# A change to a kernel

A Trainium2 kernel in raw Bass. Each change is traced through the code before it is run; then its result is given, and at the end why.

## The inputs

From the reference program:

~~~python
D_MODEL = 1024
BATCH = 1
SEQ = 256
DEPTH = 2
CTX_LEN = 256
GRID_W = 64
EPS = 1e-6
MLA_HEADS = 4
MLA_Q_RANK = 256
MLA_KV_RANK = 128
MLA_NOPE = 64
MLA_ROPE = 32
MLA_V = 64
ROPE_BASE = 10000.0
Q_BLOCK = 128
NA_HEADS = 4
NA_DIM = 64
NA_KR = 8
NA_KC = 16
ML_HEADS = 4
ML_QK = 64
ML_V = 128
ML_CHUNK = 128
N_EXPERTS = 16
D_EXPERT = 1024
EC_FACTOR = 2
MLA_W = MLA_HEADS * MLA_V
NA_W = NA_HEADS * NA_DIM
ML_W = ML_HEADS * ML_V
IN_SIZES = (MLA_Q_RANK, MLA_KV_RANK, MLA_ROPE,
            NA_W, NA_W, NA_W,
            ML_HEADS * ML_QK, ML_HEADS * ML_QK, ML_W, ML_W, 4 * ML_HEADS,
            3 * D_MODEL)
D_IN = sum(IN_SIZES)
kernel_name = 'hybrid_mla_natten_mlstm_ecmoe_diffusion'
_drawn_inputs = setup_inputs
def setup_inputs(seed: int = 0) -> dict:
    key = jax.random.key(seed)
    ks = iter(jax.random.split(key, 32))
    nrm = lambda shape, scale: jax.random.normal(next(ks), shape, jnp.float32) * scale
    L, D = DEPTH, D_MODEL
    f_bias = jnp.linspace(3.0, 6.0, ML_HEADS)
    gate_base = jnp.concatenate([jnp.zeros(ML_HEADS), f_bias, jnp.zeros(ML_HEADS), f_bias])
    return {
        'x': nrm((BATCH, SEQ, D), 1.0),
        'c': nrm((BATCH, D), 1.0),
        'ctx': nrm((BATCH, CTX_LEN, D), 1.0),
        'c_ctx': nrm((D,), 1.0),
        'w_mod': nrm((L, D, 6 * D), 0.5 * D ** -0.5),
        'b_mod': nrm((L, 6 * D), 0.02),
        'g_pre1': 1.0 + nrm((L, D), 0.02),
        'g_post1': 1.0 + nrm((L, D), 0.02),
        'g_pre2': 1.0 + nrm((L, D), 0.02),
        'g_post2': 1.0 + nrm((L, D), 0.02),
        'w_in': nrm((L, D, D_IN), D ** -0.5),
        'g_q': 1.0 + nrm((L, MLA_Q_RANK), 0.02),
        'g_kv': 1.0 + nrm((L, MLA_KV_RANK), 0.02),
        'w_uq': nrm((L, MLA_Q_RANK, MLA_HEADS, MLA_NOPE + MLA_ROPE), MLA_Q_RANK ** -0.5),
        'w_ukv': nrm((L, MLA_KV_RANK, MLA_HEADS, MLA_NOPE + MLA_V), MLA_KV_RANK ** -0.5),
        'rpb': nrm((L, NA_HEADS, 2 * NA_KR - 1, 2 * NA_KC - 1), 0.1),
        'b_ml_gates': gate_base + nrm((L, 4 * ML_HEADS), 0.1),
        'g_ml': 1.0 + nrm((L, ML_W), 0.02),
        'w_br_mla': nrm((L, MLA_W, D), MLA_W ** -0.5),
        'w_br_na': nrm((L, NA_W, D), NA_W ** -0.5),
        'w_br_ml': nrm((L, ML_W, D), ML_W ** -0.5),
        'w_out': nrm((L, D, D), D ** -0.5),
        'w_router': nrm((L, D, N_EXPERTS), D ** -0.5),
        'w_e1': nrm((L, N_EXPERTS, D, D_EXPERT), D ** -0.5),
        'w_e3': nrm((L, N_EXPERTS, D, D_EXPERT), D ** -0.5),
        'w_e2': nrm((L, N_EXPERTS, D_EXPERT, D), D_EXPERT ** -0.5),
    }
def setup_inputs(seed=0):
    import zlib
    import numpy as np
    out = dict(_drawn_inputs(seed))
    spreads = {}
    factors = {'g_post2': 3.091, 'g_q': 7.716, 'g_kv': 2.715, 'rpb': 5.281}
    for name, (base, spread) in spreads.items():
        noise = np.random.default_rng([zlib.crc32(name.encode()), seed]).standard_normal(out[name].shape)
        drawn = base * np.exp(spread * noise) if base else spread * noise
        out[name] = jnp.asarray(drawn.astype(out[name].dtype))
    for name, factor in factors.items():
        out[name] = (out[name] * factor).astype(out[name].dtype)
    return out
~~~

## The kernel

This version passes the check below. Parts that the changes do not touch are left out, as marked.

~~~python
from contextlib import ExitStack
import numpy as np
import concourse.bass as bass
from concourse import mybir
F32 = mybir.dt.float32
ALU = mybir.AluOpType
ACT = mybir.ActivationFunctionType
AX = mybir.AxisListType
P = 128
D = 1024
KD = D // P
CTX = 256
# ... lines 13 to 25 left out
N_EXP = 16
CAP = 32
GROUP = P // CAP
# ... lines 29 to 43 left out
class Layer:
    def __init__(self, n):
# ... lines 46 to 51 left out
        self.ns = len(self.streams)
        self.units = [(kind, 2 * hp + i, t) for kind in ("mla", "na") for hp in range(HEADS // 2) for t in self.chunks
                      for i in range(2)]
        self.pairs = [(h, d) for h in range(HEADS) for d in range(2)]
# ... lines 56 to 59 left out
LAYER0 = dict(
# ... lines 61 to 69 left out
    hot_ready=16, rows_scaled=16, weighted=4, gathered=16, gt_tr=4, gt_ready=4, xs_lat=8, xs_ctx=8, silu=N_EXP,
# ... lines 71 to 73 left out
def before(name, l):
    return LAYER0[name] * l
# ... lines 76 to 113 left out
def _assign_banks():
    turn = 0
    for i, name in enumerate(FIRST_PROJECTIONS + (ORDERS[0] + ORDERS[1])[len(FIRST_PROJECTIONS):]):
        if i < len(FIRST_PROJECTIONS):
            b = (4, 7, 0, 1, 2, 3)[i]
        elif i >= len(PROJECTIONS) and name in ("mk0", "mk1"):
            b = 4 + 2 * int(name[2])
        elif i == len(PROJECTIONS):
            b = 5
        elif name[:2] in ("nq", "nk", "nv"):
# ... lines 124 to 131 left out
def pj_index(l, name):
    if l == 0 and name in FIRST_PROJECTIONS:
        return FIRST_PROJECTIONS.index(name)
    return l * len(PROJECTIONS) + ORDERS[l].index(name)
GROUPS = N_EXP // GROUP
# ... lines 137 to 153 left out
def _assign_slots():
    turn, last, count = 0, {}, {f"mix{i}": 2 for i in range(4)}
    for l in range(2):
        spare = [None] * len(ring_loads(l)) + [SPARE[l].get(j) for j in range(len(EXPERT_LOADS))]
        for name in spare:
# ... lines 159 to 162 left out
            PREVIOUS.append(last.get(slot))
            last[slot] = len(SLOT_OF)
# ... lines 165 to 171 left out
def gate_block(l, n):
    n -= 1
    return BASE[l] + ring_loads(l).index(("in", l, C_BG + n % 3 * D + n // 3 * BLK if n >= 0 else C_MO + BLK, BLK))
def order_of(n):
    return EARLY_ORDER if n < EARLY else LATE_ORDER
def product_done(l, n, name):
    return before("products", l) + 7 * n + 1 + order_of(n).index(name)
# ... lines 179 to 196 left out
def max_load(layer, u):
    return BASE[layer] + ring_loads(layer).index(("max", layer, u // 4))
# ... lines 199 to 210 left out
def expert_load(l, e, m, q):
    return BASE[l] + len(ring_loads(l)) + EXPERT_LOADS.index((e, m, q))
def backbone(nc, x, c, ctx, c_ctx, w_mod, b_mod, g_pre1, g_post1, g_pre2, g_post2, w_in, g_q, g_kv, w_uq, w_ukv,
             rpb, b_ml_gates, g_ml, w_br_mla, w_br_na, w_br_ml, w_out, w_router, w_e1, w_e3, w_e2, rope, out):
    with ExitStack() as stack:
# ... lines 216 to 218 left out
        def sem(name):
            if name not in sems:
                sems[name] = stack.enter_context(nc.semaphore(name))
            return sems[name]
        layers = [Layer(0), Layer(1)]
        X = sb("X", 4, D)
# ... lines 225 to 270 left out
        ctx_acc = X[:, 0:2, :].rearrange("p a d -> p (a d)")
# ... lines 272 to 311 left out
        hots, Srs, Sgs = ([view(20480 + 512 * b, 2, 2, P), view(19200 + 256 * b, 1, 2, P)] for b in range(3))
        mod4_acc = [view(at, 512) for at in (13312, 13824, 21504, 22912)]
        XTs = [view(8192, 4, KD, P), view(6144, 4, KD, P)]
        XSTs = [[view(8192 + 2048 * b, KD, GROUP, 64) for b in range(2)],
                [view(8192 + 1024 * b, KD, GROUP, 32) for b in range(2)]]
# ... lines 317 to 352 left out
        ps = stack.enter_context(nc.psum_tensor("ps", [P, 8, 512], F32))
# ... lines 354 to 357 left out
        spare_slots = {"held": held[:, :], **{f"mix{i}": view(SLOT * i, SLOT) for i in range(4)},
                       "ctx_rows": X[:, 0:2, :].rearrange("p a d -> p (a d)"), "mixer_consts": mixer_consts[:, 0:SLOT],
# ... lines 360 to 377 left out
        def _(sp):
            for s, src in ((1, x), (0, ctx)):
                sp.dma_start(X[:, 2 * s:2 * s + 2, :], src.rearrange("a (c p) d -> p (a c) d", p=P)).then_inc(sem("x_loaded"), 16)
# ... lines 381 to 383 left out
            def spare_free(l, name):
                if (l, name) in ((0, "ctx_rows"), (1, "xst1")):
                    sp.wait_ge(sem("choice_tr"), before("choice_tr", l) + 2)
                elif name[:3] == "mix" and name[3:].isdigit():
# ... lines 388 to 390 left out
                elif name == "held":
# ... lines 392 to 395 left out
                elif name == "ctx_rows":
                    sp.wait_ge(sem("h1_tr"), 2 * 2)
                    sp.wait_ge(sem("mod_summed"), 5)
                elif name == "mixer_consts" and l == 0:
                    sp.wait_ge(sem("mg_branch"), 24)
                elif name == "mixer_consts":
                    sp.wait_ge(sem("roped"), before("roped", l) + 1)
                    sp.wait_ge(sem("proj_ready"), pj_index(l, "v3") + 1)
                elif name == "old_rows":
# ... lines 405 to 407 left out
                elif name == "params":
                    sp.wait_ge(sem("logit_parts"), before("logit_parts", l) + 2)
                elif name == "ya0":
# ... lines 411 to 414 left out
                elif name in ("ya1", "gains"):
                    sp.wait_ge(sem("x_post1"), before("x_post1", l) + layers[l].nt)
                elif name == "yg":
                    sp.wait_ge(sem("n2_rstd"), before("n2_rstd", l) + layers[l].nt)
                    sp.wait_ge(sem("mod_summed"), 4)
                elif name == "xst1":
# ... lines 421 to 423 left out
            def load(n, dst, src):
                if isinstance(SLOT_OF[n], str):
                    spare_free(0 if n < BASE[1] else 1, SLOT_OF[n])
                elif PREVIOUS[n] is not None:
                    sp.wait_ge(used, PREVIOUS[n] + 1)
                sp.dma_start(dst, src).then_inc(landed(n), 16)
            for l in range(2):
                n_ring, n_expert = BASE[l], BASE[l] + len(ring_loads(l))
                for (kind, lw, *a), j in issue_order(l):
# ... lines 433 to 476 left out
                    elif kind == "modcols":
# ... lines 478 to 484 left out
                    elif kind == "mod":
                        load(n, w_slot(n), w_mod[lw, a[1] * P:(a[1] + 1) * P, a[0] * SLOT:(a[0] + 1) * SLOT])
                    elif kind == "in":
                        load(n, w_slot(n)[:, 0:KD * a[1]].rearrange("p (k n) -> p k n", k=KD),
                             w_in[lw, :, a[0]:a[0] + a[1]].rearrange("(k p) n -> p k n", p=P))
                    elif kind == "out":
# ... lines 491 to 497 left out
            for n_out, (s, cols) in enumerate(((0, slice(0, D)), (1, slice(0, 512)), (1, slice(512, D)))):
                sp.wait_ge(sem("x_post2"), before("x_post2", 1) + n_out + 1)
                sp.dma_start(out[0, s * P:(s + 1) * P, cols], X[:, 2 + s, cols]).then_inc(sem("out_stored"), 16)
            sp.wait_ge(sem("out_stored"), 48)
        @block.gpsimd
        def _(pool):
# ... lines 504 to 735 left out
            for l, L in enumerate(layers):
# ... lines 737 to 739 left out
                for g in range(GROUPS):
# ... lines 741 to 743 left out
                    for si in range(L.ns):
                        for c2 in range(2):
                            g_ = aff[:, c2 * L.ns + si, GROUP * g:GROUP * (g + 1)].rearrange("p (e j) -> p e j", j=1)
                            own(pool.tensor_tensor(Sgs[l][:, si, c2, :].rearrange("p (e j) -> p e j", e=GROUP),
                                                   hots[l][:, si, c2, :].rearrange("p (e j) -> p e j", e=GROUP),
                                                   g_.to_broadcast([P, GROUP, CAP]), ALU.mult))
# ... lines 750 to 762 left out
        def _(pe):
# ... lines 764 to 771 left out
            def keep_busy(n, cols):
                for _ in range(n):
                    pe.matmul(ps[:, 1, 0:cols], ident[:, :], X[:, 3, 0:cols], start=True, stop=True)
            def keep_warm(n, b):
                for _ in range(n):
                    pe.matmul(ps[:, b, 256:512], ident[:, :], X[:, 3, 0:256], start=False, stop=True, skip_group_check=True)
# ... lines 778 to 819 left out
            def mod_turn(o):
# ... lines 821 to 825 left out
                for b in range(4):
                    cols = slice(128 * b, 128 * b + 128) if g == 0 else paired(b)
# ... lines 828 to 845 left out
            def project(l, name, o, pairs, release=False):
# ... lines 847 to 851 left out
                for k, (a, b) in enumerate(pairs):
                    mm = pe.matmul(o(ps[:, PROJECTION_BANK[i], :]), a, b, start=k == 0, stop=k == len(pairs) - 1)
# ... lines 854 to 866 left out
            for l, L in enumerate(layers):
                tq = L.tq
                if l == 0:
# ... lines 870 to 875 left out
                    for k in range(KD):
                        first_mod(0, k)
                        if k in (1, 3, 4, 5):
                            first_turn((1, 3, 4, 5).index(k))
                        elif k < 6:
# ... lines 881 to 883 left out
                else:
                    def h1_turn(t):
                        for k in range(KD):
                            mm = pe.matmul(ps[:, post_bank(t) + k // 4, k % 4 * P:(k % 4 + 1) * P], X[:, t, k * P:(k + 1) * P],
# ... lines 888 to 1018 left out
                def values_ml(u):
                    h, d = L.pairs[u]
# ... lines 1021 to 1034 left out
                for u, (h, d) in enumerate(L.pairs):
# ... lines 1036 to 1059 left out
                pe.wait_ge(sem("num_used"), before("num_used", l) + len(L.pairs) * L.nt // 2)
# ... lines 1061 to 1132 left out
                def gate_matmul(n, p, k, w):
# ... lines 1134 to 1137 left out
                    A, B, C = (ps[:, b, 0:L_TOKENS[l] // 2] for b in product_banks(n))
# ... lines 1139 to 1142 left out
                    if k == 0:
                        sums, tokens = before("weight_sums", l) + 4 * n, before("token_sums", l)
                        copied, added = copied_before(l, n), added_before(l, n)
                        if name == "P1":
                            if 0 < n < EARLY:
                                pe.wait_ge(sem("gate_added"), added)
                            elif n >= EARLY + 2:
                                pe.wait_ge(sem("gate_added"), added_before(l, n - 1))
                        elif name == "P2":
                            if n and n != EARLY:
                                pe.wait_ge(sem("part_copied"), copied)
                        elif name == "P6":
# ... lines 1155 to 1157 left out
                        elif name == "P5":
# ... lines 1159 to 1161 left out
                            elif n > EARLY:
                                pe.wait_ge(sem("gate_added"), added - 2)
                        elif name == "P7":
# ... lines 1165 to 1167 left out
                        elif name == "P3":
# ... lines 1169 to 1190 left out
                for i in range(nu + 2):
# ... lines 1192 to 1201 left out
                    if i < nu:
                        if 2 <= i < nu // 2:
                            score(i)
                        elif i > 1 and i % 2 == 0:
# ... lines 1206 to 1285 left out
                def turn_rows(j):
# ... lines 1287 to 1297 left out
                    for k in range(KD):
                        if k == 4 and j == L.nt - 1:
                            pe.wait_ge(sem("x_post1"), before("x_post1", l) + j + 1)
                        mm = transpose(ps[:, b + k // 4, k % 4 * P:(k % 4 + 1) * P], X[:, t, paired(k)], P)
# ... lines 1302 to 1315 left out
                def logit_sums(js):
                    pe.wait_ge(sem("lgT_ready"), before("lgT_ready", l) + (2 if js[-1] == L.nt - 1 else 1))
                    for j in js:
                        t = L.chunks[j]
                        at = (t % 2 * L.ns + L.streams.index(t // 2)) * N_EXP
# ... lines 1321 to 1328 left out
                pe.wait_ge(sem("wo_taken"), before("wo_taken", l) + o)
                firsts, last = list(range(L.nt - 1)), [L.nt - 1]
                logit_parts(firsts)
                logit_parts(last)
                logit_sums(firsts)
                logit_sums(last)
                if l:
                    keep_clock(5, 7)
                else:
                    pe.wait_ge(sem("mod_part"), 4 * KD)
                    pe.wait_ge(sem("mod_row"), 4)
                    for j in range(4):
                        mm = pe.matmul(ps[32 * j:32 * j + 32, 6, :], pick[:, 1, :], mod4_acc[j], start=True, stop=True)
                    mm.then_inc(sem("mod_summed"), 1)
                R = N_EXP * L.ns
                pe.wait_ge(sem("choice_ready"), before("choice_ready", l) + 1)
                for c2 in range(2):
                    mm = transpose(ps[0:R, 2, c2 * P:(c2 + 1) * P],
                                   aff[:, c2 * L.ns:(c2 + 1) * L.ns, :].rearrange("p s e -> p (s e)"), P)
                mm.then_inc(sem("choice_tr"), 1)
                keep_busy(6, 512)
                pe.wait_ge(sem("choice_ready"), before("choice_ready", l) + 2)
                for c2 in range(2):
                    mm = transpose(ps[:, 3, 32 * c2:32 * c2 + R], csum[0:R, c2 * P:(c2 + 1) * P], R)
                mm.then_inc(sem("choice_tr"), 1)
                keep_busy(3, 256)
                M, NT, NW = L.M, L.NT, L.NW
                nb, NB_ = NW // P, 4 * L.ns
                def gather(g, pieces):
                    pe.wait_ge(sem("rows_scaled"), before("rows_scaled", l) + 2 * L.ns * (g + 1))
                    if g >= 2:
                        pe.wait_ge(sem("ya_added"), before("ya_added", l) + 1 + NB_ * (g - 1))
                    for b, si in pieces:
                        s = L.streams[si]
                        if l == 0 and g == 0 and s:
                            pe.wait_ge(sem("mod_row"), 5)
                        for i in range(4):
                            k = 4 * b + i
                            for c2 in range(2):
# ... lines 1368 to 1378 stand in the diff
                    for si in range(L.ns):
                        for c2 in range(2):
                            mm = transpose(ps[:, 4, (2 * si + c2) * P:(2 * si + c2 + 1) * P],
                                           Sgs[l][:, si, c2, :], P)
                    mm.then_inc(sem("gt_tr"), 1)
                def scatter(g):
                    pe.wait_ge(sem("y_taken"), before("y_taken", l) + (g + 1) * GROUP)
                    pe.wait_ge(sem("gt_ready"), before("gt_ready", l) + g + 1)
                    pe.wait_ge(sem("ya_added"), before("ya_added", l) + 1 + NB_ * g)
                    for o in range(NB_):
                        si, c2, half = o // 4, (o // 2) % 2, o % 2
                        if o >= 4:
                            pe.wait_ge(sem("ya_added"), before("ya_added", l) + NB_ * g + (o - 4 + 2))
                        pe.matmul(ps[:, 4 + o % 4, :], GTs[l][:, si, c2 * P:(c2 + 1) * P], Yg[:, si, half * 512:(half + 1) * 512],
                                  start=True, stop=True).then_inc(sem("scattered"), 1)
                def sums_into_banks(os):
                    for o in os:
                        si, c2, half = o // 4, (o // 2) % 2, o % 2
                        mm = pe.matmul(ps[:, final_bank(L, o), :], ident[:, :],
                                       Ya[:, 2 * L.streams[si] + c2, half * 512:(half + 1) * 512],
                                       start=True, stop=False, skip_group_check=True)
                def last_scatter():
                    for o in range(NB_):
                        si, c2, half = o // 4, (o // 2) % 2, o % 2
                        if o < 2:
                            pe.wait_ge(sem("y_taken"), before("y_taken", l) + N_EXP + half)
                            pe.wait_ge(sem("y_half"), 2 * l + half + 1)
                        if o == 7:
                            sums_into_banks((7,))
                        pe.matmul(ps[:, final_bank(L, o), :], GTs[l][:, si, c2 * P:(c2 + 1) * P], Yg[:, si, half * 512:(half + 1) * 512],
                                  start=False, stop=True, skip_group_check=True).then_inc(sem("scattered"), 1)
# ... lines 1410 to 1416 stand in the diff
                        w = next_slot().rearrange("p (k n) -> p k n", k=2)
                        if q == 0 and e:
                            if m == 0:
                                pe.wait_ge(sem("silu"), before("silu", l) + e)
                            else:
                                pe.wait_ge(sem("hid_ready"), before("hid_ready", l) + e)
                        for k in range(2):
                            kk = 2 * q + k
                            for j in range(NT):
                                mm = pe.matmul(ps[M * j:M * j + M, m, 0:NW], XSTs[l][e // GROUP % 2][:, kk, e % GROUP, 0:M],
                                               w[:, k, j * NW:(j + 1) * NW], start=kk == 0, stop=kk == KD - 1)
# ... lines 1428 to 1433 stand in the diff
                    pe.wait_ge(sem("hid_ready"), before("hid_ready", l) + e + 1)
                    for b in range(nb):
                        mm = transpose(ps[:, 2, b * P:(b + 1) * P], hids[l][:, paired(b)], P)
                    mm.then_inc(sem("hid_tr"), 1)
                def expert_out(e):
                    if e == N_EXP - 1 and L.ns == 2:
                        sums_into_banks((4, 5))
                    pe.wait_ge(sem("hidT_ready"), before("hidT_ready", l) + e + 1)
                    if e == N_EXP - 1 and L.ns == 2:
                        sums_into_banks((6,))
                    y_bank = 1 if l and e == N_EXP - 1 else 3
                    if e and y_bank == 3:
                        pe.wait_ge(sem("y_taken"), before("y_taken", l) + e)
                    for q in range(4):
                        w = next_slot().rearrange("p (k n) -> p k n", k=2)
                        last = e == N_EXP - 1 and q == 3
                        for k, j in [(k, j) for j in range(NT) for k in range(2)] if last else [(k, j) for k in range(2) for j in range(NT)]:
                            kk = 2 * q + k
                            mm = pe.matmul(ps[M * j:M * j + M, y_bank, 0:NW],
                                           hidTs[l][:, (kk % nb) * P + (kk // nb) * M:(kk % nb) * P + (kk // nb) * M + M],
                                           w[:, k, j * NW:(j + 1) * NW], start=kk == 0, stop=kk == KD - 1)
                            if last and k == 1 and j < NT - 1:
                                mm.then_inc(sem("y_parts"), 1)
# ... lines 1457 to 1463 stand in the diff
                    if e:
                        turn_units(e - 1)
                    g, at = divmod(e, GROUP)
                    if e == N_EXP - 2:
                        pe.wait_ge(sem("ya_added"), before("ya_added", l) + 1 + NB_ * (GROUPS - 1))
                        spread_gate2()
                    if at == 1 and g:
                        if l == 0 and g == 1:
                            pe.wait_ge(sem("mod_col"), 5)
                        scatter(g - 1)
                    pieces = gather_pieces(L, g + 1)
                    if at == 2 and g + 1 < GROUPS:
                        gather(g + 1, pieces[1:2])
                    if at == 3 and g + 1 < GROUPS:
                        turn_gates(g)
                        if l == 0 and g == 0:
                            mod_turn(4)
                    if e == N_EXP - 1:
                        pe.wait_ge(sem("gt_ready"), before("gt_ready", l) + GROUPS)
                        sums_into_banks((0,))
                    if e < N_EXP:
                        expert_in(e, 1)
                    if at == 2 and g + 1 < GROUPS and L.ns == 2:
                        gather(g + 1, pieces[2:3])
                    if e:
                        expert_out(e - 1)
                    if e == N_EXP - 2:
                        turn_gates(GROUPS - 1)
                        sums_into_banks((1, 2, 3))
                    if at == 1 and g + 1 < GROUPS:
                        gather(g + 1, pieces[0:1])
                    if at == 2 and g + 1 < GROUPS and L.ns == 2:
                        gather(g + 1, pieces[3:4])
                last_scatter()
        @block.scalar
        def _(act):
            done = [0]
            def own(ins):
                done[0] += 1
                ins.then_inc(sem("act_own"), 1)
# ... lines 1504 to 1516 left out
            def norm_stat(which, t, junk):
                own(act.activation(junk, X[:, t, :], ACT.Square, accum_out=stat[:, t:t + 1]))
# ... lines 1519 to 1549 left out
            for l, L in enumerate(layers):
# ... lines 1551 to 1617 left out
                for u in range(len(L.pairs)):
                    d = L.pairs[u][1]
# ... lines 1620 to 1626 left out
                    elif u < 4:
# ... lines 1628 to 1630 left out
                act.wait_ge(sem("num_used"), before("num_used", l) + len(L.pairs) * nt // 2)
# ... lines 1632 to 1679 left out
                def part_copy(n, name, g0, g1):
                    if name in ("P2", "P7", "P3"):
                        return
                    A, B, C = (ps[:, b, 0:L_TOKENS[l] // 2] for b in product_banks(n))
# ... lines 1684 to 1706 left out
                for u in range(24):
# ... lines 1708 to 1715 left out
                    elif u % 2 == 0:
# ... lines 1717 to 1736 left out
                def post_stat(which, t, y, junk):
                    own(act.activation(junk, y, ACT.Square, accum_out=stat[:, 40 + t:41 + t]))
                    rstd(stat[:, 40 + t:41 + t], stat[:, 40 + t:41 + t], D).then_inc(sem(f"post{which}_rstd"), 1)
                o = 0
                for j, t in enumerate(L.chunks):
                    for nb in range(4):
                        if j and nb == 3:
                            act.wait_ge(sem("x_post1"), before("x_post1", l) + j)
                            norm_stat(2, L.chunks[j - 1], junk_y)
                        act.wait_ge(sem("wo_ready"), before("wo_ready", l) + o + 1)
                        at = 16 + 4 * t + nb
                        act.activation(Ym[:, t, nb * BLK:(nb + 1) * BLK], ps[:, o % 6, 0:BLK], ACT.Square, accum_out=stat[:, at:at + 1])\
                            .then_inc(sem("wo_squared"), 1)
                        o += 1
                    if j == 0 and l == 0:
                        mod_cols(3)
                    act.wait_ge(sem("post1_summed"), before("post1_summed", l) + j + 1)
                    rstd(stat[:, 40 + t:41 + t], stat[:, 40 + t:41 + t], D).then_inc(sem("post1_rstd"), 1)
                def rows_turned(j):
                    act.wait_ge(sem("xt_lo"), before("xt_lo", l) + j + 1)
                    copy(XTs[l][:, L.chunks[j], 0:4, :], ps[:, turned_bank(L, j), :].rearrange("p (k t) -> p k t", k=4))\
                        .then_inc(sem("xt_act"), 1)
                    if l == 0 and j == 0:
                        act.wait_ge(sem("xt_hi"), 1)
                        copy(XTs[0][:, 0, 4:KD, :], ps[:, turned_bank(L, 0) + 1, :].rearrange("p (k t) -> p k t", k=4))\
                            .then_inc(sem("xt_act"), 1)
                for j in range(nt):
                    rows_turned(j)
                tl = L.chunks[-1]
                act.wait_ge(sem("x_post1"), before("x_post1", l) + nt)
                own(act.activation(junk_y, X[:, tl, :], ACT.Square, accum_out=stat[:, tl:tl + 1]))
                rstd(stat[:, tl:tl + 1], stat[:, tl:tl + 1], D).then_inc(sem("n2_rstd"), 1)
                act.wait_ge(sem("lg_shift"), before("lg_shift", l) + 1)
                act.activation(lg[:, 0:2 * L.ns, :], lg[:, 0:2 * L.ns, :], ACT.Exp).then_inc(sem("lg_exp"), 1)
                act.preload_act_table(ACT.Silu)
                NW = L.NW
                def scale_rows(g):
                    for si, s in enumerate(L.streams):
                        for c2 in range(2):
# ... lines 1776 to 1782 stand in the diff
                def gathered_ctx(g):
                    for k in range(KD):
                        b, i = divmod(k, 4)
                        if i == 0:
                            act.wait_ge(sem("gathered"), gathered_by(L, g, b, 0))
                        ins = act.activation(XSTs[l][g % 2][:, k, :, 0:CAP],
                                             ps[:, 4 + b, i * P:(i + 1) * P].rearrange("p (e j) -> p e j", e=GROUP),
                                             ACT.Identity, bias=mod_col(l, SH2, k, 0), scale=mod_col(l, SC2, k, 0))
                        if i == 3:
                            ins.then_inc(sem("xs_ctx"), 1)
                def gates_turned(g):
                    act.wait_ge(sem("gt_tr"), before("gt_tr", l) + g + 1)
                    copy(GTs[l][:, 0:L.ns, :], ps[:, 4, 0:256 * L.ns].rearrange("p (s t) -> p s t", s=L.ns)).then_inc(sem("gt_ready"), 1)
                scale_rows(0)
                if L.ns == 2:
                    gathered_ctx(0)
                for e in range(N_EXP + 1):
                    if e < N_EXP:
                        act.wait_ge(used, expert_load(l, e, 0, 3) + 1)
                        if e:
                            act.wait_ge(sem("hid_ready"), before("hid_ready", l) + e)
                        act.activation(sghs[l][:, 0:NW], ps[:, 0, 0:NW], ACT.Silu).then_inc(sem("silu"), 1)
                    if e:
                        act.wait_ge(sem("hid_tr"), before("hid_tr", l) + e)
                        copy(hidTs[l][:, 0:NW], ps[:, 2, 0:NW]).then_inc(sem("hidT_ready"), 1)
                    if e == N_EXP:
                        exp_ln()
                        for j in (1, 3):
                            if j * CAP // L.M < L.NT - 1:
                                act.wait_ge(sem("y_parts"), before("y_parts", l) + j * CAP // L.M + 1)
                            else:
                                act.wait_ge(used, expert_load(l, N_EXP - 1, 2, 3) + 1)
                            si, at = y_piece(L, j)
                            copy(Yg[3 * CAP:4 * CAP, si, at:at + NW], ps[j * CAP:(j + 1) * CAP, 1 if l else 3, 0:NW])\
                                .then_inc(sem("y_half"), 1)
                    g, at = divmod(e, GROUP)
                    if e == N_EXP - 2:
                        gate2_taken(G2s[l])
                        gates_turned(GROUPS - 1)
                    if at == 1 and g + 1 < GROUPS:
                        scale_rows(g + 1)
                    if at == 2 and g + 1 < GROUPS and L.ns == 2:
                        gathered_ctx(g + 1)
                    if at == 3 and g + 1 < GROUPS:
# ... lines 1827 to 1829 left out
                def post_last(j):
                    act.wait_ge(sem("scattered"), before("scattered", l) + 4 * L.ns * (GROUPS - 1) + 2 * (j + 1))
# ... lines 1832 to 1837 left out
                def post_halves(j):
                    t = L.chunks[j]
                    at, part = stat[:, 40 + t:41 + t], stat[:, 48 + j:49 + j]
                    for half in range(2):
                        act.wait_ge(sem("scattered"), before("scattered", l) + 4 * L.ns * (GROUPS - 1) + 2 * j + half + 1)
# ... lines 1843 to 1866 left out
        def _(dve):
# ... lines 1868 to 1887 left out
            def mod_part(o, k):
                lw = 1 if o == 5 else 0
                n = BASE[lw] + ring_loads(lw).index(("mod", *MOD_GROUPS[o], k))
# ... lines 1891 to 1917 left out
            def norm_rows(t):
                dve.wait_ge(sem("n1_rstd"), t + 1)
                dve.tensor_scalar(xn1[:, t, :], X[:, t, :], stat[:, t:t + 1], None, ALU.mult).then_inc(sem("n1_xn"), 1)
# ... lines 1921 to 1932 left out
            for l, L in enumerate(layers):
# ... lines 1934 to 1983 left out
                def exponents(u):
                    h, d = L.pairs[u]
# ... lines 1986 to 1997 left out
                def weigh(u):
                    h, d = L.pairs[u]
                    dve.wait_ge(sem("sc_ready"), before("sc_ready", l) + h + 1)
                    for s in range(4):
# ... lines 2002 to 2005 left out
                        elif s < 2:
# ... lines 2007 to 2013 left out
                def head_out(u):
                    h, d = L.pairs[u]
# ... lines 2016 to 2036 left out
                np_ = len(L.pairs)
# ... lines 2038 to 2089 left out
                def row_max(i):
# ... lines 2091 to 2098 left out
                    dve.tensor_reduce(stat[:, 32 + i % 2:33 + i % 2], ps[:, i % 2, 0:n_], AX.X, ALU.max, negate=True)\
# ... lines 2100 to 2114 left out
                def gate_add(n, quarter, g0, g1):
                    A, B, C = (ps[:, b, 0:L_TOKENS[l] // 2] for b in product_banks(n))
                    early_ = n < EARLY
                    last, src, dst, copied = dict(C11=("P2", B, g0[:, half1], 1), C12=("P3", C, g1[:, half1], 2 if early_ else 3),
                                                  C22=("P7", A, g1[:, half2], 3), C21=("P7", A, g0[:, half2], 4))[quarter]
                    dve.wait_ge(sem("products"), product_done(l, n, last))
# ... lines 2121 to 2123 left out
                for i in range(nu + 3):
# ... lines 2125 to 2130 left out
                    elif i < nu and i % 2 == 0:
# ... lines 2132 to 2187 left out
                def post1(j, t):
# ... lines 2189 to 2191 left out
                    for nb in range(4):
                        o = 4 * j + nb
                        cols = slice(nb * BLK, (nb + 1) * BLK)
                        if nb == 3 and j == nt - 1:
                            dve.wait_ge(sem("shift_ready"), l + 1)
                            dve.tensor_reduce(shl[:, 0:ns, :], ps[:, 6, 0:P * ns].rearrange("p (s k e) -> p s e k", s=ns, k=KD),
                                              AX.X, ALU.add).then_inc(sem("shift_taken"), 1)
                        dve.wait_ge(sem("wo_squared"), before("wo_squared", l) + o + 1)
                        if nb == 3:
                            dve.tensor_reduce(stat[:, 40 + t:41 + t], stat[:, 16 + 4 * t:20 + 4 * t], AX.X, ALU.add)\
# ... lines 2202 to 2205 left out
                    if j == nt - 1:
                        dve.scalar_tensor_tensor(out=X[:, t, 0:512], in0=Ym[:, t, 0:512], scalar=stat[:, 40 + t:41 + t],
                                                 in1=X[:, t, 0:512], op0=ALU.mult, op1=ALU.add).then_inc(sem("x_half"), 1)
                    rest = slice(512 if j == nt - 1 else 0, D)
                    dve.scalar_tensor_tensor(out=X[:, t, rest], in0=Ym[:, t, rest], scalar=stat[:, 40 + t:41 + t], in1=X[:, t, rest],
# ... lines 2211 to 2218 left out
                def logits_of(j):
                    t = L.chunks[j]
                    si = L.streams.index(t // 2)
# ... lines 2222 to 2237 left out
                dve.wait_ge(sem("shift_taken"), l + 1)
                for j in range(nt):
                    logits_of(j)
                dve.wait_ge(sem("logits_used"), before("logits_used", l) + nt)
                def per_token(at):
                    return stat[:, at:at + 2 * ns].rearrange("p (a e) -> p a e", e=1).to_broadcast([P, 2 * ns, N_EXP])
                own(dve.tensor_reduce(stat[:, 52:52 + 2 * ns], lgs, AX.X, ALU.max, negate=True))
                dve.tensor_tensor(lgs, lgs, per_token(52), ALU.add).then_inc(sem("lg_shift"), 1)
                dve.wait_ge(sem("lg_exp"), before("lg_exp", l) + 1)
                own(dve.tensor_reduce(stat[:, 56:56 + 2 * ns], lgs, AX.X, ALU.add))
                own(dve.reciprocal(stat[:, 60:60 + 2 * ns], stat[:, 56:56 + 2 * ns]))
                dve.tensor_tensor(af, lgs, per_token(60), ALU.mult).then_inc(sem("choice_ready"), 1)
                if l == 0:
                    dve.wait_ge(sem("mod_summed"), 4)
                dve.wait_ge(sem("choice_tr"), before("choice_tr", l) + 1)
                for r in range(CAP // 8):
                    left = wk[r % 2][0:R, :] if r else ps[0:R, 2, 0:SEQ]
                    own(dve.max(top8[0:R, :], left))
                    own(dve.match_replace(wk[(r + 1) % 2][0:R, :], top8[0:R, :], left, -1.0))
                own(dve.tensor_scalar(msk[0:R, :], wk[0][0:R, :], 0.0, None, ALU.is_lt))
                own(dve.tensor_tensor_scan(out=affT[0:R, :], data0=ones[0:R, 0:1].to_broadcast([R, SEQ]), data1=msk[0:R, :],
                                           initial=0.0, op0=ALU.mult, op1=ALU.add))
                dve.tensor_tensor(csum[0:R, :], affT[0:R, :], msk[0:R, :], ALU.mult).then_inc(sem("choice_ready"), 1)
                dve.wait_ge(sem("choice_tr"), before("choice_tr", l) + 2)
                ranks = ps[:, 3, 0:64].rearrange("p (c r) -> p c r", c=2)
                io = iota[:, :].rearrange("p (a j) -> p a j", a=1).to_broadcast([P, GROUP, CAP])
                def one_hot(g):
                    if g:
                        dve.wait_ge(sem("weighted"), before("weighted", l) + g)
                        dve.wait_ge(sem("rows_scaled"), before("rows_scaled", l) + 2 * ns * g)
                    for si in range(ns):
                        for c2 in range(2):
                            at = si * N_EXP + GROUP * g
                            pm = (pmT if g else ranks)[:, c2, at:at + GROUP].rearrange("p (e j) -> p e j", j=1).to_broadcast([P, GROUP, CAP])
                            dve.tensor_tensor(hots[l][:, si, c2, :].rearrange("p (e j) -> p e j", e=GROUP), io, pm, ALU.is_equal)\
                                .then_inc(sem("hot_ready"), 1)
                one_hot(0)
                own(dve.tensor_copy(pmT[:, :, 0:R], ranks[:, :, 0:R]))
                if l == 0:
# ... lines 2277 to 2290 stand in the diff
                        si, c2, half = o // 4, (o // 2) % 2, o % 2
                        y = Ya[:, 2 * L.streams[si] + c2, half * 512:(half + 1) * 512]
                        dve.wait_ge(sem("scattered"), before("scattered", l) + g * NB_ + (o + 1))
                        dve.tensor_tensor(y, y, ps[:, 4 + o % 4, :], ALU.add).then_inc(sem("ya_added"), 1)
                gathered_lat(0)
                for e in range(N_EXP + 1):
                    g, at = divmod(e, GROUP)
                    if at == 0 and g + 1 < GROUPS:
                        one_hot(g + 1)
                    if at == 1 and g:
                        scatter_add(g - 1)
                    if at == 2 and g + 1 < GROUPS:
                        gathered_lat(g + 1)
                    if e < N_EXP:
                        dve.wait_ge(sem("silu"), before("silu", l) + e + 1)
                        dve.wait_ge(used, expert_load(l, e, 1, 3) + 1)
                        dve.tensor_tensor(hids[l][:, 0:NW], sghs[l][:, 0:NW], ps[:, 1, 0:NW], ALU.mult)\
                            .then_inc(sem("hid_ready"), 1)
                    if e == N_EXP:
                        for j in (0, 2):
                            if j * CAP // L.M < L.NT - 1:
                                dve.wait_ge(sem("y_parts"), before("y_parts", l) + j * CAP // L.M + 1)
                            else:
                                dve.wait_ge(used, expert_load(l, N_EXP - 1, 2, 3) + 1)
                            si, at = y_piece(L, j)
                            dve.tensor_copy(Yg[3 * CAP:4 * CAP, si, at:at + NW], ps[j * CAP:(j + 1) * CAP, 1 if l else 3, 0:NW])\
                                .then_inc(sem("y_taken"), 1)
                    elif e:
                        ee = (e - 1) % GROUP
                        dve.wait_ge(used, expert_load(l, e - 1, 2, 3) + 1)
                        for j in range(4):
                            si, at = y_piece(L, j)
                            ins = dve.tensor_copy(Yg[ee * CAP:(ee + 1) * CAP, si, at:at + NW],
                                                  ps[j * CAP:(j + 1) * CAP, 3, 0:NW])
                        ins.then_inc(sem("y_taken"), 1)
                def scaled(j):
                    t = L.chunks[j]
                    if j % 2 == 0:
                        dve.wait_ge(sem("g2_taken"), before("g2_taken", l) + j + 2)
# ... lines 2330 to 2337 left out
                        dve.wait_ge(sem("post2_squared"), before("post2_squared", l) + 2 * j + half + 1)
                        cols = slice(half * 512, half * 512 + 512)
                        own(dve.tensor_tensor(Ya[:, t, cols], ps[:, final_bank(L, 2 * j + half), :], G2s[l][:, t // 2, cols], ALU.mult))
                def residual(j):
                    t = L.chunks[j]
                    dve.wait_ge(sem("post2_rstd"), before("post2_rstd", l) + j + 1)
                    for cols in (slice(0, 512), slice(512, D)) if t == 3 and l else (slice(0, D),):
                        dve.scalar_tensor_tensor(out=X[:, t, cols], in0=Ya[:, t, cols], scalar=stat[:, 40 + t:41 + t], in1=X[:, t, cols],
                                                 op0=ALU.mult, op1=ALU.add).then_inc(sem("x_post2"), 1)
                for j in range(2):
                    if l or j == 0:
                        scaled_halves(j)
                    else:
                        scaled(j)
                    residual(j)
                if l == 0:
                    diagonal(0)
                    diagonal(1)
                    h1_bank(0, 0)
                    h1_bank(1, 0)
                    h1_bank(0, 1)
                    scaled(2)
                    residual(2)
                    scaled(3)
                    residual(3)
                    diagonal(2)
                    diagonal(3)
                    h1_bank(2, 0)
                    h1_bank(3, 0)
def mod_streams(o):
    return (1,) if o == 5 else (0, 1)
def post_bank(t):
    return (4, 6, 0, 2)[t]
def turned_bank(L, j):
    return ((2, 6) if L.nt == 2 else (4, 6, 0, 4))[j]
def parts_bank(L, j):
    return ((4, 0) if L.nt == 2 else (2, 2, 2, 6))[j]
def final_bank(L, o):
    si, c2, half = o // 4, (o // 2) % 2, o % 2
    return (post_bank(2 * si + c2) if L.ns == 2 else 4 + 2 * c2) + half
# ... lines 2378 to 2385 stand in the diff
    return [0, 1] + [s for s in (2, 3) if (s <= t if d == 0 else s >= t)]
def span(L, d, s):
    if L.n and s < 2:
        return 2, 4, 2 * P if d else P
    if d == 0:
        return s, 4, 0
    if s < 2:
        return 0, 4, P - s * P
    return 2, s + 1, P if s == 2 else 0
def paired(b):
    return slice(2 * P * (b // 2) + b % 2, 2 * P * (b // 2) + 2 * P, 2)
def turned_rows(a):
    return a.rearrange("p (r c) -> p r c", c=GRID_W)[:, :, ::-1]
def y_piece(L, j):
    return (j % 2, (j // 2) * L.NW) if L.ns == 2 else (0, j * L.NW)
_INS = ['x', 'c', 'ctx', 'c_ctx', 'w_mod', 'b_mod', 'g_pre1', 'g_post1', 'g_pre2', 'g_post2', 'w_in', 'g_q', 'g_kv',
        'w_uq', 'w_ukv', 'rpb', 'b_ml_gates', 'g_ml', 'w_br_mla', 'w_br_na', 'w_br_ml', 'w_out',
        'w_router', 'w_e1', 'w_e3', 'w_e2']
def kernel(**inputs):
    import numpy as _np
    import concourse.bacc as _bacc
    from concourse import mybir as _mybir
    from concourse.bass_utils import run_bass_kernel_spmd as _run
    nc = _bacc.Bacc("TRN2", target_bir_lowering=False, num_devices=1)
    arrays, args = {}, []
    for name in _INS:
        a = _np.ascontiguousarray(inputs[name])
        arrays[f"in_{name}_dram"] = a
        args.append(nc.dram_tensor(f"in_{name}_dram", a.shape, _mybir.dt.from_np(a.dtype), kind="ExternalInput").ap())
    a = rope_table()
    arrays["rope_dram"] = a
    args.append(nc.dram_tensor("rope_dram", a.shape, _mybir.dt.from_np(a.dtype), kind="ExternalInput").ap())
    args.append(nc.dram_tensor("out_0_dram", (1, SEQ, D), _mybir.dt.from_np(_np.dtype("float32")), kind="ExternalOutput").ap())
    backbone(nc, *args)
    r = _run(nc, [arrays], core_ids=[0])
    return r.results[0]["out_0_dram"]
~~~

## The check

Each version is built for the chip and then run in the instruction-level simulator with its race detector on. The run must end, and the outputs must be finite and agree with the reference within bounds. A version can fail by a data race, a semaphore race, a deadlock, NaN or inf, wrong values, a read of memory that it has not written, or a refusal by the build. The simulator fills memory that was never written with NaN and refuses most reads of bytes that still belong to an earlier tile.

## Change 1, to the kernel above

~~~diff
--- before.py
+++ after.py
@@ -1368,11 +1368,17 @@
                                 mm = pe.matmul(ps[:, 4 + 2 * s + b, i * P:(i + 1) * P], X[:, 2 * s + c2, paired(k)],
                                                Srs[l][:, si, c2, :], start=c2 == 0, stop=c2 == 1)
                         mm.then_inc(sem("gathered"), 1)
+                def gather_pair(kp):
+                    for k in (2 * kp, 2 * kp + 1):
+                        for c2 in range(2):
+                            mm = pe.matmul(ps[:, 6 + k // 4, k % 4 * P:(k % 4 + 1) * P], X[:, 2 + c2, paired(k)], Srs[1][:, 0, c2, :],
+                                           start=c2 == 0, stop=c2 == 1)
+                    mm.then_inc(sem("gathered"), 1)
                 def turn_gates(g):
                     pe.wait_ge(sem("weighted"), before("weighted", l) + g + 1)
                     if g == GROUPS - 1:
                         pe.wait_ge(sem("g2_taken"), before("g2_taken", l) + 2 * L.ns)
-                    last = 2 * min(g + 2, GROUPS)
+                    last = 2 * min(g + 2, GROUPS) + first_pairs(L, 1)
                     pe.wait_ge(sem("xs_lat"), before("xs_lat", l) + last)
                     if L.ns == 2:
                         pe.wait_ge(sem("xs_ctx"), before("xs_ctx", l) + last)
@@ -1410,7 +1416,7 @@
                 def expert_in(e, m):
                     for q in range(4):
                         if e % GROUP == 0 and m == 0:
-                            x_at = 2 * (e // GROUP) + q // 2 + 1
+                            x_at = q + 1 if l and e == 0 else 2 * (e // GROUP) + first_pairs(L, 1) + q // 2 + 1
                             pe.wait_ge(sem("xs_lat"), before("xs_lat", l) + x_at)
                             if L.ns == 2:
                                 pe.wait_ge(sem("xs_ctx"), before("xs_ctx", l) + x_at)
@@ -1428,6 +1434,8 @@
                         mm.then_inc(used, 1)
                         if l == 0 and e == 0 and m == 0 and q == 0:
                             gather(0, gather_pieces(L, 0)[3:4])
+                        if l and e == 0 and m == 0 and q == 0:
+                            gather_pair(3)
                         if l and e >= N_EXP - 2 and q < 3:
                             keep_warm(2, m)
                 def turn_units(e):
@@ -1457,7 +1465,12 @@
                         mm.then_inc(used, 1)
                         if l and e >= N_EXP - 2 and q < 3:
                             keep_warm(2 if e == N_EXP - 2 else 1, y_bank)
-                gather(0, gather_pieces(L, 0)[0:3])
+                if l:
+                    pe.wait_ge(sem("rows_scaled"), before("rows_scaled", l) + 2)
+                    for kp in range(3):
+                        gather_pair(kp)
+                else:
+                    gather(0, gather_pieces(L, 0)[0:3])
                 for e in range(N_EXP + 1):
                     if e < N_EXP:
                         expert_in(e, 0)
@@ -1776,7 +1789,7 @@
                             n = 2 * L.ns * g + 2 * si + c2
                             act.wait_ge(sem("hot_ready"), before("hot_ready", l) + n + 1)
                             if g and si == 0 and c2 == 0:
-                                act.wait_ge(sem("gathered"), before("gathered", l) + 2 * L.ns * g)
+                                act.wait_ge(sem("gathered"), before("gathered", l) + 2 * L.ns * g + first_pairs(L, g))
                             t = 2 * s + c2
                             act.activation(Srs[l][:, si, c2, :], hots[l][:, si, c2, :], ACT.Identity, scale=stat[:, t:t + 1])\
                                 .then_inc(sem("rows_scaled"), 1)
@@ -2277,14 +2290,17 @@
                     mod_row(4)
                 NW, NB_ = L.NW, 4 * ns
                 def gathered_lat(g):
+                    pairs = l and g == 0
                     for k in range(KD):
                         b, i = divmod(k, 4)
-                        if i == 0:
+                        if pairs and k % 2 == 0:
+                            dve.wait_ge(sem("gathered"), before("gathered", l) + k // 2 + 1)
+                        elif i == 0:
                             dve.wait_ge(sem("gathered"), gathered_by(L, g, b, ns - 1))
                         ins = dve.tensor_scalar(XSTs[l][g % 2][:, k, :, (ns - 1) * CAP:ns * CAP],
                                                 ps[:, 6 + b, i * P:(i + 1) * P].rearrange("p (e j) -> p e j", e=GROUP),
                                                 mod_col(l, SC2, k, 1), mod_col(l, SH2, k, 1), ALU.mult, ALU.add)
-                        if i == 3:
+                        if i == 3 or pairs and k % 2:
                             ins.then_inc(sem("xs_lat"), 1)
                 def scatter_add(g):
                     for o in range(NB_):
@@ -2378,8 +2394,10 @@
 def gather_pieces(L, g):
     order = [(b, si) for b in range(2) for si in range(L.ns)] if g == 0 else [(b, si) for si in reversed(range(L.ns)) for b in range(2)]
     return order
+def first_pairs(L, g):
+    return 2 if L.n and g else 0
 def gathered_by(L, g, b, si):
-    return before("gathered", L.n) + 2 * L.ns * g + gather_pieces(L, g).index((b, si)) + 1
+    return before("gathered", L.n) + 2 * L.ns * g + first_pairs(L, g) + gather_pieces(L, g).index((b, si)) + 1
 def keys_of(t, d):
     if t < 2:
         return [s for s in range(2) if (s <= t if d == 0 else s >= t)]
~~~

### Trace

1. The hunks, in diff order.
 - PE gains `gather_pair(kp)`: two k columns into `ps[:, 6 + k // 4, ...]`, reading `X[:, 2 + c2]` and `Srs[1]`, one `gathered` increment. `turn_gates` adds `first_pairs(L, 1)` to `last`.
 - `expert_in`: `x_at` becomes `q + 1` for layer 1, e = 0, and is shifted by `first_pairs` otherwise.
 - `gather_pair(3)` is issued after m = 0, q = 0 of expert 0 in layer 1.
 - The opening gather of layer 1 becomes a `rows_scaled` wait plus pairs 0, 1, 2.
 - ACT `scale_rows`: the `gathered` target is shifted.
 - DVE `gathered_lat`: in layer 1, g = 0 it waits and increments per pair.
 - `first_pairs` is new, and `gathered_by` is shifted by it.

2. `gathered` counts. Layer 0 has ns = 2, so 4 pieces times 4 groups give 16, matching `gathered=16`. Layer 1 has ns = 1. Group 0 now gives 4 (pairs 0 to 3) and groups 1 to 3 give 2 each, 10 in all. For g = 1, `gathered_by` yields 16 + 2 + 2 + index + 1 = 21 and 22, the fifth and sixth increments of the layer. For g = 3 it yields 16 + 6 + 2 + 1 = 25 and 26, the last two. The counts agree.

3. Could ACT overwrite `Srs[1]` before pair 3 has read it? For g = 1, `scale_rows` waits for 16 + 2 + 2 = 20, which is pair 3's increment. For g = 3 it waits for 16 + 6 + 2 = 24, the end of g = 2. Both targets cover every reader of the old rows.

4. `xs_lat` counts. In layer 1, g = 0, `i == 3 or pairs and k % 2` fires at k = 1, 3, 5, 7: four increments, with k = 3 and k = 7 counted once each. Later groups give two. Expert 0 waits for 8 + 1, 8 + 2, 8 + 3, 8 + 4 at q = 0 to 3 and reads kk = 2q and 2q + 1, exactly pair q. Expert 4 starts at 8 + 2 + 2 + 0 + 1 = 13, the fifth increment; expert 12 starts at 8 + 6 + 2 + 1 = 17, the ninth. In layer 0 `first_pairs` is 0, so `xs_ctx` keeps its targets. `turn_gates(0)` asks for 8 + 4 + 2 = 14, after both increments of g = 1; `turn_gates(3)` asks for 8 + 8 + 2 = 18, the final total.

5. Can the late pair 3 stop the machine? At q = 0 PE needs `xs_lat` 9, which DVE gives after pair 0. Pair 3 is then issued before q = 3 asks for 12. DVE waits for 17, 18, 19, 20 in turn; pairs 0 to 2 are issued before any expert matmul. ACT's target of 20 sits at e = 1, after pair 3 in PE's stream. No cycle appears.

6. Operands and first writes. `Srs[1]` is a view of 1, 2, P, so `[:, 0, c2, :]` is [128, 128]. `X[:, 2 + c2, paired(k)]` is the latent stream, as s = 1 gave before. Column ends are at most 512. The wait `rows_scaled` before + 2 equals the former 2 * ns * (0 + 1). Both scaled row blocks are thus written before pair 0. Each k accumulates over c2 = 0 and 1 with `start` on the first. A later `start=True` in the bank clears bits, not data, and no earlier column group is still open, so finished columns survive.

7. Bank use by time. Pair 0 writes bank 6, columns 0:256 (k = 0, 1); pair 1 writes bank 6, columns 256:512 (k = 2, 3). Pair 2 writes bank 7, columns 0:256; pair 3 writes bank 7, columns 256:512. All outputs cover 128 partitions, hence all four quadrants. Formerly a piece filled all four k columns of one bank before its single increment, so DVE opened a bank only once PE had left it.

8. What now keeps DVE's read of bank 6 away from pair 1's write? DVE executes `dve.wait_ge(sem("gathered"), before("gathered", l) + k // 2 + 1)`. At k = 0 that is 17, met when pair 0 completes. It then reads `ps[:, 6, 0:128]` and `ps[:, 6, 128:256]`. On PE, `for kp in range(3): gather_pair(kp)` has no wait between trips, and `gather_pair` contains none. Pair 1's four matmuls into bank 6 are therefore unordered against these two reads, and naturally run beside them. The columns are disjoint, but the Trainium skill's PSUM page says that the hazard is per bank × quadrant: a TensorE write and a VectorE read there collide even at different addresses, with an error raised and wrong read data.

9. Does bank 7 fare better? DVE reads k = 4 and 5 after 19 (pair 2). Pair 3 follows expert 0's q = 0 matmuls, whose `xs_lat` target of 9 proves only that DVE finished bank 6's first pair. It does not order DVE's reads of bank 7, columns 0:256. Pair 3 may therefore write bank 7 during them: a second unordered pair, though its actual overlap depends on timing.

10. Do disjoint quadrants excuse it, as in the y path? In layer 1 the last `expert_out` releases `y_parts` while PE continues in the same bank, but at `ps[M * j:M * j + M, ...]` with M = 32, another quadrant from the one being copied. That separation is absent from the pairs, which span all 128 partitions. The same-bank exposure stays open.

11. Other readers of `gathered` or `xs_lat` might stand in omitted lines; nothing is concluded from them. Added code does not grow any allocation.

12. Weighing: the counters, slot reuse and progress all close. The open fault is PE's pair 1 write to bank 6 against DVE's pair 0 read of bank 6, with bank 7 as a second instance. Nothing orders the first on any schedule, and it is met before expert 0 of layer 1 can finish its input products. The forecast is a PSUM bank conflict reported as a data race; the remaining doubt is whether the detector compares banks or only bytes.

Verdict before the run: it fails with a data race (chance of passing: 18 in 100).

### Result

The version failed with a data race.

~~~text
PsumBankConflict: PSUM bank conflict (core 0): DVE READ(ps) and the earlier PE WRITE(ps) both use PSUM bank 6, partitions 0-31, and nothing orders them: the earlier instruction is PE instruction #3484 and engine DVE is only synchronized with PE instructions through #3480.
Prior Instruction I-6633 :  PE Matmult out=[dt.float32@ps_set+3456:[[4096, 128], [1, 128]]] in=[dt.float32@arena_set+19584:[[24080, 128], [1, 128]], dt.float32@X_set+3329:[[4096, 128], [2, 128]]] start_tensor_calc=False stop_tensor_calc=True tile_size=(128, 128) tile_position=(0, 0)  update:S[gathered]++1
Current Instruction I-12468 : DVE TensorScalarPtr wait:S[gathered]>=17 out=[dt.float32@arena_set+8192:[[24080, 128], [1, 128]]] in=[dt.float32@ps_set+3072:[[4096, 128], [1, 128]], dt.float32@modT_set+161:[[192, 128], [1, 1]], dt.float32@modT_set+133:[[192, 128], [1, 1]]] op0=AluOpType.mult reverse0=False op1=AluOpType.add reverse1=False apply_transpose=False is_tensor_scalar_addr=False is_scalar_tensor_tensor=False is_tensor_tensor_scan=False negate_second_output=False 
~~~

## Trying a fix

Steps 8 and 9 found this. I-6633 writes offset 3456 (k = 3, pair 1); I-12468 reads 3072 (k = 0) after `gathered` 17, both in bank 6. Each pair needs its own bank, 4 to 7, mending bank 7 too; an added wait would serialise the pairs.

~~~diff
--- before.py
+++ after.py
@@ -1372,5 +1372,5 @@
                     for k in (2 * kp, 2 * kp + 1):
                         for c2 in range(2):
-                            mm = pe.matmul(ps[:, 6 + k // 4, k % 4 * P:(k % 4 + 1) * P], X[:, 2 + c2, paired(k)], Srs[1][:, 0, c2, :],
+                            mm = pe.matmul(ps[:, 4 + kp, k % 2 * P:(k % 2 + 1) * P], X[:, 2 + c2, paired(k)], Srs[1][:, 0, c2, :],
                                            start=c2 == 0, stop=c2 == 1)
                     mm.then_inc(sem("gathered"), 1)
@@ -2298,6 +2298,7 @@
                         elif i == 0:
                             dve.wait_ge(sem("gathered"), gathered_by(L, g, b, ns - 1))
+                        bank, c = (4 + k // 2, k % 2) if pairs else (6 + b, i)
                         ins = dve.tensor_scalar(XSTs[l][g % 2][:, k, :, (ns - 1) * CAP:ns * CAP],
-                                                ps[:, 6 + b, i * P:(i + 1) * P].rearrange("p (e j) -> p e j", e=GROUP),
+                                                ps[:, bank, c * P:(c + 1) * P].rearrange("p (e j) -> p e j", e=GROUP),
                                                 mod_col(l, SC2, k, 1), mod_col(l, SH2, k, 1), ALU.mult, ALU.add)
                         if i == 3 or pairs and k % 2:
~~~

PE writes pair kp into bank 4 + kp, and DVE reads that bank only after the pair's increment. No later pair touches it, and expert 0's `xs_lat` waits end all four reads before `gather(1, ...)` or `turn_gates(0)` reuses a bank. Counts stay unchanged. The new risk is an earlier user of banks 4 and 5 in left-out lines; the choice and `rows_scaled` waits likely order it. Chance of passing: 90 in 100.

The patched version passed the check.

The pass confirms that, under the checker, with separate banks no pair's write shares a bank with an unordered read of another pair, and that no earlier user of banks 4 and 5 conflicts; the forecast's "likely" there was a guess at left-out lines. It was not run on a chip. The patch cures the fault and keeps the split, giving up only banks 4 and 5 for that time. "an added wait would serialise the pairs" overstates: only pairs sharing a bank, 0 with 1 and 2 with 3, would need one. For the same reason "Each pair needs its own bank" is too strong: two pairs may share a bank if the later write is ordered after the earlier read.

## Why change 1 failed

The deciding rule is the Trainium skill's PSUM page: a TensorE write and a VectorE read of one bank × quadrant must be ordered, whatever the columns. Before the change, one `gathered` increment followed all four k columns of a bank, so DVE opened it after PE's last write there. A chip would be at risk too: on real overlap the page reports `PSUM_COLLISION` and mostly wrong read data. Whether these two overlap on a chip was not measured.

The trace in hindsight. The forecast before change 1 was right, and step 8 decided it. Recounted: 4 + 3·2 = 10 layer-1 `gathered` increments, reaching 26; `xs_lat` targets 13, 14, 17 and 18 hold. Step 9's second exposure, in bank 7, was not reported; the patched version lacks it, with pair 2 in bank 6 and pair 3 in bank 7. The result settles step 12's doubt: the checker compares banks and partitions, not bytes alone. Step 10's M = 32 rests partly on the left-out Layer lines, though the layer-1 `XSTs` width of 32 supports it.

To carry over. When a change splits one completion signal into several so that a reader starts earlier, check whether any later piece of the writer goes to the same PSUM bank and a quadrant of the piece just released with nothing that orders it after the read; disjoint columns do not separate them.
